# A change to a kernel

A Trainium2 kernel in Tile. Each change is traced through the code before it is run; then its result is given, and at the end why.

## The inputs

From the reference program:

~~~python
D_MODEL = 1024
BATCH = 1
SEQ = 2048
DEPTH = 1
CHUNK = 64
N_META = 16
N_MIXERS = 4
NORM_EPS = 1e-6
S5_GROUP = 16
S5_GROUPS = D_MODEL // S5_GROUP
S5_STATE = 64
S5_DT_MIN = 1e-3
S5_DT_MAX = 1e-1
RG_WIDTH = (4 * D_MODEL // 3) // 64 * 64
RG_BLOCKS = 16
RG_BLOCK = RG_WIDTH // RG_BLOCKS
RG_CONV = 4
RG_C = 8.0
SB_HEADS = 16
SB_HEAD_DIM = D_MODEL // SB_HEADS
SB_QBLOCK = 128
HG_HEADS = 8
HG_HEAD_DIM = D_MODEL // HG_HEADS
HG_BLOCK = math.gcd(CHUNK, N_META)
D_FF = (8 * D_MODEL // 3 + 127) // 128 * 128
FFN_CONV = 3
kernel_name = 'hybrid_streaming_encoder'
_first_inputs = setup_inputs
_narrow_inputs = setup_inputs
~~~

The reference program's inputs, by name, type and shape:

~~~text
x: float32 [1, 2048, 1024]
meta_tokens: float32 [16, 1024]
norm_mix: float32 [1, 1024]
norm_ffn: float32 [1, 1024]
s5_w_in: float32 [1, 1024, 1024]
s5_lam_re: float32 [1, 64, 64]
s5_lam_im: float32 [1, 64, 64]
s5_log_dt: float32 [1, 64]
s5_b_re: float32 [1, 64, 64, 16]
s5_b_im: float32 [1, 64, 64, 16]
s5_c_re: float32 [1, 64, 16, 64]
s5_c_im: float32 [1, 64, 16, 64]
s5_d: float32 [1, 1024]
s5_w_glu: float32 [1, 1024, 2048]
rg_w_in: float32 [0, 1024, 2688]
rg_conv_w: float32 [0, 4, 1344]
rg_conv_b: float32 [0, 1344]
rg_w_a: float32 [0, 16, 84, 84]
rg_b_a: float32 [0, 1344]
rg_w_i: float32 [0, 16, 84, 84]
rg_b_i: float32 [0, 1344]
rg_lambda: float32 [0, 1344]
rg_w_out: float32 [0, 1344, 1024]
sb_w_qkv: float32 [0, 1024, 3072]
sb_q_norm: float32 [0, 64]
sb_k_norm: float32 [0, 64]
sb_w_out: float32 [0, 1024, 1024]
hg_w_in: float32 [0, 1024, 4096]
hg_gamma: float32 [1, 1024]
hg_o_norm: float32 [0, 1024]
hg_w_out: float32 [0, 1024, 1024]
ffn_w_up: float32 [1, 1024, 5632]
ffn_conv_w: float32 [1, 3, 5632]
ffn_conv_b: float32 [1, 5632]
ffn_w_down: float32 [1, 2816, 1024]
~~~

## The kernel

This version passes the check below. Parts that the changes do not touch are left out, as marked.

~~~python
import itertools
import math
from contextlib import ExitStack
import concourse.bass as bass
import concourse.tile as tile
from concourse import mybir
from concourse.masks import make_identity
from concourse._compat import with_exitstack
F16 = mybir.dt.float16
F32 = mybir.dt.float32
AF = mybir.ActivationFunctionType
ALU = mybir.AluOpType
P = 128
D = 1024
DK = 8
T = 16
NCB = 8
G = 8
FF = 2816
NF = 22
EPS = 1e-6
WS = 16.0
YS = 0.25
GS = 64.0
AS = 1.0 / 16.0
def _split(v, bits):
    m, e = math.frexp(v)
    return math.ldexp(math.floor(m * 2.0 ** bits), e - bits)
TWO_PI = 2.0 * math.pi
# ... lines 30 to 32 left out
RND = 1.5 * 2.0 ** 23
PI_IN = 3.1415925
@with_exitstack
def tile_kernel(ctx: ExitStack, tc: tile.TileContext, x, meta, norm_mix, norm_ffn, w_in, lam_re, lam_im, log_dt,
                b_re, b_im, c_re, c_im, d_skip, w_glu, w_up, conv_w, conv_b, w_down, out):
    nc = tc.nc
    V, A, PE, PO, SY = nc.vector, nc.scalar, nc.tensor, nc.gpsimd, nc.sync
    x3 = x[0].rearrange("(k t) d -> t k d", t=T)
    o3 = out[0].rearrange("(k t) d -> t k d", t=T)
    const = ctx.enter_context(tc.tile_pool(name="const", bufs=1))
    dram = ctx.enter_context(tc.tile_pool(name="dram", bufs=1, space=bass.MemoryType.DRAM))
    ident = const.tile([P, P], F32, name="ident")
    make_identity(nc, ident)
    mhalf = const.tile([P, 1], F32, name="mhalf")
    V.memset(mhalf, -0.5)
    gains = const.tile([P, 16], F32, name="gains")
    cwt = const.tile([P, 4, 44], F32, name="cwt")
    yd = dram.tile([T, P, D], F32, name="yd")
    ymd = dram.tile([P, 2, NCB], F32, name="ymd")
    h1d = dram.tile([T, P, D], F32, name="h1d")
    hd = [dram.tile([8, 64, 28 * P], F16, name=f"hd{i}") for i in range(2)]
    def rstd_of(pool, ss, n, nm):
        ms = pool.tile([P, 1], F32, tag="ms", bufs=4, name=f"ms{nm}")
        PO.tensor_scalar(ms[:n], ss[:n], 1.0 / D, EPS, op0=ALU.mult, op1=ALU.add)
        r = pool.tile([P, 1], F32, tag="rs", bufs=4, name=f"rs{nm}")
        PO.tensor_tensor(r[:n], ms[:n], mhalf[:n], op=ALU.pow)
        return r
    def mm3(ps, sh, sl, mh, ml, first, last):
        PE.matmul(out=ps, lhsT=sh, rhs=mh, start=first, stop=False)
        PE.matmul(out=ps, lhsT=sh, rhs=ml, start=False, stop=False)
        PE.matmul(out=ps, lhsT=sl, rhs=mh, start=False, stop=last)
    ctx.enter_context(tc.manual_schedule())
    psum = ctx.enter_context(tc.tile_pool(name="psum", bufs=2, space=bass.MemoryType.PSUM))
    cl = ctx.enter_context(ExitStack())
    big = cl.enter_context(tc.tile_pool(name="big", bufs=1))
    gl = cl.enter_context(tc.tile_pool(name="gl", bufs=1))
    wg, yT, gps, wg_eng = [], {}, {}, [PO]
    def alloc_wg():
        wg.extend(big.tile([P, DK, 2 * D], F16, tag=f"big{i}", name=f"wg{i}") for i in range(2))
    def split_wg(i, pool, tag, bufs):
        dk, hh = divmod(i, 2)
        cs_ = slice(D * hh, D * hh + D)
        st = pool.tile([P, D], F32, tag=tag, bufs=bufs, name=f"gst{dk}_{hh}")
        PO.dma_start(out=st, in_=w_glu[0, dk * P:(dk + 1) * P, cs_])
        yield
        if wg_eng[0] is V:
            V.tensor_scalar(wg[0][:, dk, cs_], st, GS, None, op0=ALU.mult)
            V.scalar_tensor_tensor(wg[1][:, dk, cs_], st, GS, wg[0][:, dk, cs_], op0=ALU.mult, op1=ALU.subtract)
        else:
            A.activation(st, st, AF.Copy, scale=GS)
            A.copy(wg[0][:, dk, cs_], st)
            PO.tensor_tensor(wg[1][:, dk, cs_], st, wg[0][:, dk, cs_], op=ALU.subtract)
    yts = {}
    def tile_of_step(n):
        return n // 2 + 8 * (n % 2)
    def load_y(t, tile_of, d0=0, d1=DK):
        yts[t] = tile_of("yt", [P, D], F32, f"yt{t}_{d0}")
        SY.dma_start(out=yts[t][:, 0:P * (d1 - d0)], in_=yd[tile_of_step(t), :, P * d0:P * d1])
    def prep_y(t, tile_of, d0=0, d1=DK, eng=A):
        w = P * (d1 - d0)
        if t not in yT:
            yT[t] = gl.tile([P, 2, DK, P], F16, tag="yT", bufs=2, name=f"yT_{t}")
        yt = yts.pop(t)
        yh = [tile_of("yh", [P, D], F16, f"yh{t}_{d0}_{i}") for i in range(2)]
        if eng is A:
            A.activation(yh[0][:, 0:w], yt[:, 0:w], AF.Copy, scale=YS)
        else:
            V.tensor_scalar(yh[0][:, 0:w], yt[:, 0:w], YS, None, op0=ALU.mult)
        V.scalar_tensor_tensor(yh[1][:, 0:w], yt[:, 0:w], YS, yh[0][:, 0:w], op0=ALU.mult, op1=ALU.subtract)
        for i in range(2):
            SY.dma_start_transpose(out=yT[t][:, i, d0:d1], in_=yh[i][:, 0:w])
    def glu_mm(t, d0=0, d1=DK):
        if t not in gps:
            tags = ("u", "u", "v", "v") if t % 2 == 0 else ("t", "t", "y", "y")
            gps[t] = [psum.tile([P, 512], F32, tag=tags[i], name=f"g{t}_{i}") for i in range(4)]
        for dk in range(d0, d1):
            for (a, b) in ((0, 0), (0, 1), (1, 0)):
                for o in range(4):
                    PE.matmul(out=gps[t][o], lhsT=yT[t][:, a, dk], rhs=wg[b][:, dk, 512 * o:512 * o + 512],
                              start=(dk == 0 and a + b == 0), stop=(dk == DK - 1 and a == 1))
    with ExitStack() as c2:
        ld = c2.enter_context(tc.tile_pool(name="ld", bufs=2, side="right"))
        s5 = c2.enter_context(tc.tile_pool(name="s5", bufs=1, side="right"))
        hnT = [big.tile([P, DK, T, P], F16, tag=f"big{i}", name=f"hnT{i}") for i in range(2)]
        hmT = [big.tile([P, DK, T], F16, name=f"hmT{i}") for i in range(2)]
        hl = s5.tile([P, 2, 2, D], F16, tag="yf", name="hl")
        junk = s5.tile([P, D], F32, tag="Toep", name="junk")
        xslots = {}
        def load_x(r, eng):
            if r == T:
                xt = s5.tile([P, D], F32, tag="tmp", name="xm")
            elif r < 3 or r >= 13:
                tag, bufs = (("S", 2), ("S", 2), ("Z", 1))[r if r < 3 else r - 13]
                xt = s5.tile([P, D], F32, tag=tag, bufs=bufs, name=f"xt{r}")
            else:
                if r % 2:
                    tag, bufs = (("Win", 1), ("CA", 2), ("CA", 2), ("U", 2), ("U", 2))[(r - 3) // 2]
                    xslots[r // 2] = s5.tile([P, 2, D], F32, tag=tag, bufs=bufs, name=f"xs{r}")
                xt = xslots[(r - 1) // 2 if r % 2 == 0 else r // 2][:, 1 - r % 2]
            n = P if r < T else T
            eng.dma_start(out=xt[:n], in_=x3[T - 1 - r] if r < T else meta)
            return xt
        def norm_a(r, xt):
            n = P if r < T else T
            ss = ld.tile([P, 1], F32, tag="ss", bufs=4, name=f"ss{r}")
            A.activation(junk[:n], xt[:n], AF.Square, accum_out=ss[:n])
            return rstd_of(ld, ss, n, f"a{r}")
        def norm_b(r, xt, rs):
            n = P if r < T else T
            hi, lo = hl[:n, r % 2, 0], hl[:n, r % 2, 1]
            A.activation(hi, xt[:n], AF.Copy, scale=rs[:n])
            V.scalar_tensor_tensor(lo, xt[:n], rs[:n], hi, op0=ALU.mult, op1=ALU.subtract)
            for t, s in zip(hnT if r < T else hmT, (hi, lo)):
                SY.dma_start_transpose(out=t[:, :, r, :] if r < T else t, in_=s)
        NG = NCB * G
        pre = s5.tile([P, NG, T + 1], F32, name="pre")
        pim = s5.tile([P, NG, T + 1], F32, name="pim")
        coef = s5.tile([P, 4, NG], F32, name="coef")
        asc = s5.tile([P, 7, 2, 32], F32, name="asc")
        sgn = const.tile([P, 1], F32, name="sgn")
        eye = const.tile([P, T], F32, name="eye")
        ddg = s5.tile([P, NCB, T], F32, name="ddg")
        def setup_load():
            gst = ld.tile([16, P], F32, tag="gst", bufs=1, name="gst")
            SY.dma_start(out=gst[0:8], in_=norm_mix[0].rearrange("(a p) -> a p", p=P))
            SY.dma_start(out=gst[8:16], in_=norm_ffn[0].rearrange("(a p) -> a p", p=P))
            return gst
        def setup(gst):
            tg = psum.tile([P, 512], F32, tag="t", name="tg")
            PE.transpose(out=tg[:, 0:16], in_=gst, identity=ident[:16, :16])
            V.tensor_scalar(gains[:, 0:8], tg[:, 0:8], WS, None, op0=ALU.mult)
            V.tensor_copy(gains[:, 8:16], tg[:, 8:16])
        def zero_kd():
            zero = ld.tile([P, 7 * T], F32, tag="zero", bufs=1, name="zero")
            V.memset(zero, 0.0)
            for i in range(2):
                SY.dma_start(out=kd[i].rearrange("h g x -> (h g) x")[:, 0:7 * T], in_=zero)
        def params():
            V.memset(sgn[0:64], 1.0)
            V.memset(sgn[64:128], -1.0)
            lst = ld.tile([64, 2, 2, 64], F32, tag="lst", bufs=1, name="lst")
            for i, l in enumerate((lam_re, lam_im)):
                for c in range(2):
                    A.dma_start(out=lst[:, i, c], in_=l[0])
            ldt = ld.tile([64, 1], F32, tag="ldt", bufs=1, name="ldt")
            A.dma_start(out=ldt, in_=log_dt.rearrange("a g -> g a"))
            def tmp(nm):
                t = ld.tile([P, NG], F32, tag=f"q_{nm}", bufs=1, name=f"q_{nm}")
                return t
            ee, mag, n, s, hs, co, abm = (tmp(v) for v in ("ee", "mag", "n", "s", "hs", "co", "abm"))
            V.memset(ee, math.e)
            dt = ld.tile([64, 1], F32, tag="dt", bufs=1, name="dt")
            yield
            PO.tensor_tensor(dt, ee[:64, 0:1], ldt, op=ALU.pow)
            yield
            zst = ld.tile([64, 2, 2, 64], F32, tag="zst", bufs=1, name="zst")
            V.tensor_scalar(zst, lst, dt, None, op0=ALU.mult)
            yield
            lam = ld.tile([P, 4, NG], F32, tag="lam", bufs=1, name="lam")
            tl = psum.tile([P, 4, NG], F32, tag="t", name="tl")
            for j, src in enumerate((lst, zst)):
                for i in range(2):
                    PE.transpose(out=tl[:, 2 * j + i], in_=src[:, i].rearrange("g c p -> g (c p)"),
                                 identity=ident[:64, :64])
            V.tensor_copy(lam, tl)
            lr, li, z, an = (lam[:, i] for i in range(4))
            dcol = ld.tile([P, NCB], F32, tag="dcol", bufs=1, name="dcol")
            SY.dma_start(out=dcol, in_=d_skip[0].rearrange("(cb c) -> c cb", c=P))
            yield
            for i in range(16):
                PO.tensor_tensor(mag[:, 4 * i:4 * i + 4], ee[:, 4 * i:4 * i + 4], z[:, 4 * i:4 * i + 4], op=ALU.pow)
                if i % 2:
                    yield
            V.tensor_reduce(eye, ident.rearrange("p (g h) -> p h g", h=T), axis=mybir.AxisListType.X, op=ALU.add)
            V.tensor_scalar(n, an, 1.0 / TWO_PI, RND, op0=ALU.mult, op1=ALU.add)
            V.tensor_tensor(ddg, dcol.unsqueeze(2).to_broadcast([P, NCB, T]),
                            eye.unsqueeze(1).to_broadcast([P, NCB, T]), op=ALU.mult)
            V.tensor_scalar(n, n, -RND, None, op0=ALU.add)
            for cst in (CW1, CW2, CW3):
                V.scalar_tensor_tensor(an, n, -cst, an, op0=ALU.mult, op1=ALU.add)
            V.tensor_scalar(an, an, PI_IN, -PI_IN, op0=ALU.min, op1=ALU.max)
            yield
            A.activation(s, an, AF.Sin)
            A.activation(hs, an, AF.Sin, scale=0.5)
            den, t1, t2, cr, ci = (tmp(v) for v in ("den", "t1", "t2", "cr", "ci"))
            V.memset(pre[:, :, 0], 1.0)
# ... lines 219 to 235 left out
            V.tensor_tensor(t1, t1, t2, op=ALU.add)
            V.tensor_tensor(s, s, co, op=ALU.subtract)
            V.tensor_tensor(cr, t1, den, op=ALU.mult)
            V.tensor_tensor(ci, s, den, op=ALU.mult)
            V.tensor_copy(coef[:, 0], cr)
            V.tensor_scalar(coef[:, 1], ci, sgn, -1.0, op0=ALU.mult, op1=ALU.mult)
            V.tensor_scalar(coef[:, 2], cr, sgn, -1.0, op0=ALU.mult, op1=ALU.mult)
            V.tensor_copy(coef[:, 3], ci)
            yield
            m = 1
            while m < T:
# ... lines 247 to 250 left out
                w = [s5.tile([P, 2, NG, 8], F32, tag="wit", bufs=2, name=f"pw{m}_{i}") for i in range(2)]
# ... lines 252 to 255 left out
                V.tensor_tensor(w[3][:, :, :m], pim[:, :, a_], cr_, op=ALU.mult)
                V.tensor_tensor(pre[:, :, b_], w[0][:, :, :m], w[1][:, :, :m], op=ALU.subtract)
                V.tensor_tensor(pim[:, :, b_], w[2][:, :, :m], w[3][:, :, :m], op=ALU.add)
                m *= 2
                yield
            ta = psum.tile([P, 512], F32, tag="t", name="ta")
            for i, t in enumerate((pre, pim)):
                for e in range(2):
                    PE.matmul(out=ta[64 * e:64 * e + 64, 32 * i:32 * i + 32], lhsT=ident[:, 0:64],
                              rhs=t.rearrange("p (q e) t -> p e q t", e=2)[:, e, :, T], start=True, stop=True)
            V.tensor_copy(asc[:, 0].rearrange("p a b -> p (a b)"), ta[:, 0:64])
            yield
            for l in range(6):
                r0, i0 = asc[:, l, 0], asc[:, l, 1]
                t3 = ld.tile([P, 32], F32, tag="t3", bufs=1, name=f"t3_{l}")
                t4 = ld.tile([P, 32], F32, tag="t4", bufs=1, name=f"t4_{l}")
                V.tensor_tensor(t3, r0, r0, op=ALU.mult)
                V.tensor_tensor(t4, i0, i0, op=ALU.mult)
                V.scalar_tensor_tensor(asc[:, l + 1, 1], r0, 2.0, i0, op0=ALU.mult, op1=ALU.mult)
                V.tensor_tensor(asc[:, l + 1, 0], t3, t4, op=ALU.subtract)
                if l % 2:
                    yield
        kd = [dram.tile([T, G, 23 * T], F32, name=f"kd{i}") for i in range(2)]
        ud = [dram.tile([T, P, P + 1], F32, name=f"ud{i}") for i in range(3)]
        wv = w_in[0].rearrange("(dk p) n -> p dk n", p=P)
        wt, U = {}, {}
        def load_win(cb):
            if 0 < cb < 3:
                st = s5.tile([P, DK, P], F32, tag="wit", bufs=2, name=f"wst{cb}")
            else:
                st = ld.tile([P, DK, P], F32, tag="wst", bufs=1, name=f"wst{cb}")
            SY.dma_start(out=st, in_=wv[:, :, cb * P:(cb + 1) * P])
            return st
        def split_win(cb, st):
            wp = ld.tile([P, 2, DK, 16, 8], F16, tag="win", bufs=3, name=f"win{cb}")
            ws = [wp[:, i] for i in range(2)]
            for dk in range(DK):
                src = st[:, dk].rearrange("p (g h) -> p h g", h=16)
                A.activation(ws[0][:, dk], src, AF.Copy, scale=gains[:, dk:dk + 1])
                V.scalar_tensor_tensor(ws[1][:, dk], src, gains[:, dk:dk + 1], ws[0][:, dk], op0=ALU.mult,
                                       op1=ALU.subtract)
                yield
            wt[cb] = [t.rearrange("p dk h g -> p dk (h g)") for t in ws]
        um = {}
        ump = {}
        def emit_u_meta(cbs):
            ps = psum.tile([P, len(cbs), T], F32, tag="t", name=f"um{cbs[0]}")
            for i, cb in enumerate(cbs):
                wh, wl = wt[cb]
                for dk in range(DK):
                    mm3(ps[:, i], wh[:, dk], wl[:, dk], hmT[0][:, dk], hmT[1][:, dk], dk == 0, dk == DK - 1)
                ump[cb] = ps[:, i]
        def evict_u_meta(cb):
            um[cb] = s5.tile([P, T], F32, tag="um", bufs=3, name=f"ums{cb}")
            A.activation(um[cb], ump.pop(cb)[:, ::-1], AF.Copy, scale=1.0 / WS)
# ... lines 311 to 313 left out
        def emit_u(cb, q, part=None, w=1, tag=0, dks=range(DK)):
            wh, wl = wt[cb]
            if (cb, q) not in ups:
                ups[cb, q] = psum.tile([P, 4, P], F32, tag=utags[tag], name=f"u{cb}_{q}")
            ps = ups[cb, q]
            r = slice(0, 4) if part is None else slice(part, part + w)
            rr = slice(4 * q + r.start, 4 * q + r.stop)
            for dk in dks:
                mm3(ps[:, r], wh[:, dk], wl[:, dk], hnT[0][:, dk, rr], hnT[1][:, dk, rr], dk == 0, dk == DK - 1)
        def evict_u(cb, q):
            if cb not in um:
                if cb not in ump:
                    emit_u_meta([cb])
                evict_u_meta(cb)
            tag = "us" if cb > 2 or len(done) > 11 else ("us", "us", "sta", "stb")[len(done) % 4]
            us = s5.tile([P, 4, P + 1], F32, tag=tag, bufs=2 if tag == "us" else 1, name=f"us{cb}_{q}")
            PO.tensor_copy(us[:, :, 0:1], um[cb][:, 4 * q:4 * q + 4].unsqueeze(2))
            A.activation(us[:, :, 1:P + 1], ups.pop((cb, q)), AF.Copy, scale=1.0 / WS)
            SY.dma_start(out=ud[cb % 3][4 * q:4 * q + 4].rearrange("r c k -> c r k"), in_=us)
            done.add((cb, q))
        def load_u(cb):
            U[cb] = s5.tile([P, 2, G, P + 1], F32, tag="U", bufs=2, name=f"U{cb}")
            for f in range(2):
                SY.dma_start(out=U[cb][:, f], in_=ud[cb % 3][8 * f:8 * f + 8].rearrange(
                    "r (h g) k -> (r h) g k", g=G))
        Win, CA, Toep, Bb, Z, S, WI, CS, KS = {}, {}, {}, {}, {}, {}, {}, {}, {}
        def load_bc(cb, eng=PO):
            gs = slice(G * cb, G * cb + G)
            xs = []
            for i in range(2):
                t = s5.tile([P, G, T], F32, tag=f"X{i}", name=f"X{i}_{cb}")
                for c, b in enumerate((b_re, b_im) if i == 0 else (b_im, b_re)):
                    eng.dma_start(out=t[64 * c:64 * c + 64], in_=b[0, gs].rearrange("g p h -> p g h"))
                xs.append(t)
            ct = s5.tile([P, 3, 64], F32, tag="ct", name=f"ct{cb}")
            for i, cc in enumerate((c_re, c_im, c_re)):
                eng.dma_start(out=ct[:, i], in_=cc[0, gs].rearrange("g h p -> (g h) p"))
            return xs, ct
        def gen_b(cb, xs):
            gs = slice(G * cb, G * cb + G)
            cf = [coef[:, i, gs].unsqueeze(2).to_broadcast([P, G, T]) for i in range(4)]
            bb = s5.tile([P, G + 1, T], F32, tag="bb", bufs=2, name=f"bb{cb}")
            bs = s5.tile([P, G, T], F32, tag="bs", name=f"bs{cb}")
            t1 = s5.tile([P, G, T], F32, tag="bt1", name=f"bt1_{cb}")
            t2 = s5.tile([P, G, T], F32, tag="bt2", name=f"bt2_{cb}")
# ... lines 359 to 366 left out
            yield
            V.tensor_tensor(bs, t1, t2, op=ALU.subtract)
            yield
            Bb[cb] = bb
            WI[cb] = []
            sh = [P, G, 8, T]
            for f in range(2):
                wit = s5.tile([P, G, 8, T], F32, tag="wit", bufs=2, name=f"wit{cb}_{f}")
                tm = s5.tile([P, G, 8, T], F32, tag="tmp", name=f"wtm{cb}_{f}")
# ... lines 376 to 385 left out
        def transp(cb):
            win = s5.tile([P, 2, G, P], F32, tag="Win", name=f"Win{cb}")
            for f in range(2):
                for gq in range(2):
                    pt = psum.tile([P, 4, P], F32, tag="t", name=f"wt{cb}_{f}_{gq}")
                    for i in range(4):
                        PE.transpose(out=pt[:, i], in_=WI[cb][f][:, 4 * gq + i].rearrange("p a b -> p (a b)"),
                                     identity=ident)
                    A.copy(win[:, f, 4 * gq:4 * gq + 4], pt)
            Win[cb] = win
        def transp_c(cb, ct):
            pc = psum.tile([P, 2, P], F32, tag="t", name=f"pc{cb}")
            for i in range(2):
                PE.transpose(out=pc[:, i], in_=ct[:, i:i + 2].rearrange("p a b -> p (a b)"), identity=ident)
            cs = s5.tile([P, 2, G, T], F32, tag="cs", name=f"cs{cb}")
            A.activation(cs[:, 0].rearrange("p a b -> p (a b)"), pc[:, 0], AF.Copy, scale=sgn)
            A.activation(cs[:, 1].rearrange("p a b -> p (a b)"), pc[:, 1], AF.Copy, scale=-1.0)
            CS[cb] = cs
        def gen_c(cb):
            cs = CS[cb]
            ca = s5.tile([P, G, T + 1, T], F32, tag="CA", bufs=2, name=f"CA{cb}")
            sh = [P, 4, T + 1, T]
            for gh in range(2):
                g4 = slice(4 * gh, 4 * gh + 4)
                gg = slice(G * cb + 4 * gh, G * cb + 4 * gh + 4)
                tm = s5.tile([P, 4, T + 1, T], F32, tag="tmp", name=f"ctm{cb}_{gh}")
# ... lines 412 to 420 left out
        def emit_k(cb):
            ca = CA[cb]
            kp = psum.tile([P, 2, 256], F32, tag="t", name=f"kp{cb}")
# ... lines 424 to 434 left out
            ks = s5.tile([P, 2, 256], F32, tag="ks", name=f"ks{cb}")
            A.copy(ks, kp)
            k_ = kd[cb % 2]
            for i in range(4):
                SY.dma_start(out=k_.rearrange("h (b i) x -> i h b x", i=4)[i, :, :, 7 * T:],
                             in_=ks[32 * i:32 * i + 16])
        def load_toep(cb):
            k_ = kd[cb % 2]
            tp = s5.tile([P, G, 256], F32, tag="Toep", name=f"Toep{cb}")
            for r in range(8):
                SY.dma_start(out=tp[16 * r:16 * r + 16], in_=k_[:, :, 16 * r:16 * r + 256])
            Toep[cb] = tp
        def emit_v(cb, tag="v"):
            s = s5.tile([P, 4, 2, P], F32, tag="S", bufs=2, name=f"S{cb}")
            for q2 in range(2):
                vp = psum.tile([P, 2, 2, P], F32, tag=tag, name=f"vp{cb}_{q2}")
                for q in range(2):
                    for c in range(2):
                        for f in range(2):
                            for e in range(2):
                                g = 4 * q2 + 2 * q + e
                                PE.matmul(out=vp[64 * e:64 * e + 64, q, c],
                                          lhsT=Win[cb][:, f, g, 64 * c:64 * c + 64], rhs=U[cb][:, f, g, 0:P],
                                          start=(f == 0), stop=(f == 1))
                A.copy(s[:, 2 * q2:2 * q2 + 2].rearrange("p a b c -> p (a b c)"),
                       vp.rearrange("p a b c -> p (a b c)"))
            S[cb] = s
        def cstep(cb, l, dst, src, n, nm):
# ... lines 463 to 465 left out
            ta = s5.tile([P, 4, 2, 64], F32, tag="sta", name=f"sta{nm}")
            tb = s5.tile([P, 4, 2, 64], F32, tag="stb", name=f"stb{nm}")
            V.tensor_tensor(ta[:, :, :, :n], s[:, :, :, src], fr, op=ALU.mult)
            V.tensor_tensor(tb[:, :, :, :n], s[:, :, :, src], fi, op=ALU.mult)
            yield
            V.tensor_tensor(s[:, :, :, dst], s[:, :, :, dst], ta[:, :, :, :n], op=ALU.add)
            yield
            V.tensor_tensor(s[:, :, 0, dst], s[:, :, 0, dst], tb[:, :, 1, :n], op=ALU.subtract)
            V.tensor_tensor(s[:, :, 1, dst], s[:, :, 1, dst], tb[:, :, 0, :n], op=ALU.add)
            yield
        def scan(cb):
# ... lines 477 to 489 left out
        def emit_z(cb):
            z = s5.tile([P, G, P], F32, tag="Z", name=f"Z{cb}")
            for c in range(2):
                for e in range(2):
                    SY.dma_start(out=z.rearrange("p (q e) k -> p e q k", e=2)[64 * c:64 * c + 64, e],
                                 in_=S[cb][64 * e:64 * e + 64, :, c])
            Z[cb] = z
        def emit_y(cb, mid=None):
            u, tp, ca, z = U[cb], Toep[cb], CA[cb], Z[cb]
            mp = psum.tile([P, 2], F32, tag="y", name=f"mp{cb}")
# ... lines 500 to 506 left out
            mf = s5.tile([P, 2], F32, tag="mf", name=f"mf{cb}")
            A.activation(mf, mp, AF.Gelu_apprx_tanh)
            A.dma_start(out=ymd[:, :, cb], in_=mf)
            yf = s5.tile([P, T, G, T], F32, tag="yf", name=f"yf{cb}")
            for gp in range(4):
                yp = psum.tile([P, 2, 256], F32, tag="y", name=f"yp{cb}_{gp}")
# ... lines 513 to 524 left out
        def drive(*gens):
            gens = list(gens)
            while gens:
                for g in list(gens):
                    if next(g, 0) == 0:
                        gens.remove(g)
        cst = s5.tile([44, 4, P], F32, tag="ks", name="cst")
        def load_cst():
            for i in range(4):
                src = conv_w[0, i] if i < 3 else conv_b[0]
                SY.dma_start(out=cst[:, i], in_=src.rearrange("(a p) -> a p", p=P))
# ... lines 536 to 604 left out
        tcv = psum.tile([P, 4, 44], F32, tag="t", name="tcv")
# ... lines 606 to 611 left out
        NY = (5, 7)
        def s5_tile(kind, shape, dt, nm):
            if kind == "yt" and nm == "yt0_0":
                return ld.tile(shape, dt, tag="wst", bufs=1, name=nm)
            tag, bufs = ("us", 2) if kind == "yh" else ("U", 2) if nm[2] == "1" else ("S", 2)
            return s5.tile(shape, dt, tag=tag, bufs=bufs, name=nm)
        def wg_load(i):
            wgs.append(split_wg(i, ld, "win", 3))
            next(wgs[i])
        def wg_split(i0, i1, eng=PO):
            for i in range(i0, i1):
                wg_eng[0] = eng
                next(wgs[i], 0)
                if i + 3 < 16:
                    wg_load(i + 3)
# ... lines 627 to 630 left out
            def uq(i, dks=range(DK)):
                if i < len(take):
                    emit_u(*take[i], dks=dks)
                    if DK - 1 in dks:
                        evict_u(*take[i])
# ... lines 636 to 644 left out
                wn += 1
            if p:
                emit_y(p - 1)
            if pen:
                fills.append(prep_y(0, s5_tile, 0, NY[0]) for _ in range(1))
            fills = itertools.chain(*fills)
            for _ in range(4):
                next(fills)
            drive(fills, scan(p))
            transp_c(p + 1, ct)
            uq(0)
            load_u(p + 1)
            emit_k(p)
            uq(1)
            load_toep(p)
            emit_z(p)
            transp(p + 1)
            uq(2, range(0, 4))
            if pen:
                wg_split(0, 3)
            emit_v(p + 1, "t" if pen else "v")
            if p + 2 < NCB:
                bcn = load_bc(p + 2)
            uq(2, range(4, DK))
            uq(3)
        p = NCB - 1
        drive(gen_c(p))
        emit_k(p)
        glu_mm(0, 0, 1)
        wg_split(3, 6)
        drive(scan(p))
        emit_y(p - 1)
        load_toep(p)
        emit_z(p)
        glu_mm(0, 1, 3)
        load_y(1, s5_tile, 0, NY[1])
        load_y(0, s5_tile, NY[0], NY[1])
        wg_split(6, 12, V)
        emit_y(p)
        glu_mm(0, 3, NY[0])
        prep_y(1, s5_tile, 0, NY[1], V)
        prep_y(0, s5_tile, NY[0], NY[1], V)
        wg_split(12, 16, V)
    hc2 = ctx.enter_context(tc.tile_pool(name="hc2", bufs=1, side="right"))
    hc = [hc2.tile([P, 28, 8, 64], F16, name=f"hc{i}") for i in range(2)]
    m2T = hc2.tile([P, DK, 4], F16, name="m2T")
    fw = ctx.enter_context(tc.tile_pool(name="fw", bufs=1, side="right"))
    NP = NF // 2
    units, loads, users = [], [], {}
    for kb_ in range(2):
        ms_ = range(2 * NP)
        seq_ = [(0, 1), (0, 2)] + [(1, 1), (1, 2)] * (kb_ == 0)
        for m in ms_:
            seq_ += [(m, i) for i in (1, 2, 6, 7, 4, 5, 3) if (m, i) not in seq_]
        units += [("u", kb_, m, i) for m, i in seq_]
        units += [("d", 2 * kb_ + r, f, n2) for r in range(2) for f in range(NF) for n2 in range(2)]
    for k, x_, m, i in units:
        need = [("d", x_, m)] if k == "d" else [("u", x_, m, 0)] + [("u", x_, m, 1)] * (i not in (1, 2))
        for l in need:
            users[l] = (k, x_, m, i)
            if l not in loads:
                loads.append(l)
    wst, wc, wtmp, ring = {}, {}, {}, {}
    pos = {"load": 0, "unit": 0}
    uindex = {u: i for i, u in enumerate(units)}
    NR = 10
    NW = 3
    def w_load():
        if pos["load"] < len(loads):
            l = loads[pos["load"]]
            t = wst[l] = fw.tile([P, D], F32, tag="wst", bufs=NW, name=f"fst{pos['load']}")
            if l[0] == "u":
                m, ab = divmod(l[2], 2)
                c = 2 * m + NF * ab + l[3]
                SY.dma_start(out=t.rearrange("p (dk n) -> p dk n", n=P),
                             in_=w_up[0].rearrange("(dk p) n -> p dk n", p=P)[:, :, c * P:(c + 1) * P])
            else:
                SY.dma_start(out=t, in_=w_down[0, l[2] * P:(l[2] + 1) * P])
            pos["load"] += 1
    def w_unit():
        n = pos["unit"]
        if n >= len(units):
            return
        pos["unit"] += 1
        k, x_, m, i = units[n]
        if k == "u":
            st = [wst[l] for l in (("u", x_, m, 0), ("u", x_, m, 1)) if l in wst]
            lo_, hi_ = slice(0, 512), slice(512, 1024)
            if i == 6:
                tm = wtmp[x_, m] = ring[0].tile([P, 512], F32, tag="wtmp", bufs=1, name=f"wtmp{n}")
                PO.tensor_tensor(tm, st[1][:, lo_], st[0][:, lo_], op=ALU.subtract)
                PO.tensor_tensor(st[1][:, lo_], st[1][:, hi_], st[1][:, lo_], op=ALU.subtract)
                PO.tensor_tensor(st[0][:, lo_], st[1][:, lo_], st[0][:, lo_], op=ALU.add)
                PO.tensor_tensor(st[0][:, hi_], st[0][:, hi_], st[0][:, lo_], op=ALU.subtract)
            src = {1: (0, lo_), 2: (0, hi_), 6: (0, lo_), 7: (1, lo_), 4: (0, hi_), 3: (1, hi_)}.get(i)
            src = wtmp.pop((x_, m)) if i == 5 else st[src[0]][:, src[1]]
        else:
            src = wst["d", x_, m][:, 512 * i:512 * i + 512]
        sl_ = n % NR
        w = wc[units[n]] = (fw if sl_ < 4 else ring[0]).tile([P, 2, 512], F16, tag=f"wc{sl_}", bufs=1, name=f"wc{n}")
        A.activation(w[:, 0], src, AF.Copy, scale=GS)
        V.scalar_tensor_tensor(w[:, 1], src, GS, w[:, 0], op0=ALU.mult, op1=ALU.subtract)
        for l in [l for l in wst if users[l] == units[n]]:
            del wst[l]
            w_load()
    def w_units(upto):
        while pos["unit"] <= upto:
            if pos["unit"] >= len(units):
                return
            w_unit()
    with ExitStack() as c3:
        gp = c3.enter_context(tc.tile_pool(name="gp", bufs=2, side="right"))
        x2 = {}
        def load_x2(t):
            if t < T:
                x2[t] = gp.tile([P, D], F32, tag="x2", name=f"x2_{t}")
                PO.dma_start(out=x2[t], in_=x3[tile_of_step(t)])
        hns = {}
        def split2(dst, src):
            A.copy(dst[:, 0], src)
            V.tensor_tensor(dst[:, 1], src, dst[:, 0], op=ALU.subtract)
        def glu_post(t):
            pt, h1 = gps.pop(t), x2.pop(t)
            j, odd = divmod(t, 2)
            sg = gp.tile([P, D], F32, tag="sg", bufs=1, name=f"sg{t}")
            ss = gp.tile([P, 1], F32, tag="ss", name=f"ss2_{t}")
            for o in range(2):
                cs_ = slice(512 * o, 512 * o + 512)
                A.activation(sg[:, cs_], pt[2 + o], AF.Sigmoid, scale=1.0 / (GS * YS))
                V.scalar_tensor_tensor(sg[:, cs_], pt[o], 1.0 / (GS * YS), sg[:, cs_], op0=ALU.mult, op1=ALU.mult)
                V.tensor_tensor(h1[:, cs_], sg[:, cs_], h1[:, cs_], op=ALU.add)
            SY.dma_start(out=h1d[tile_of_step(t)], in_=h1)
            A.activation(sg, h1, AF.Square, accum_out=ss)
            rs = rstd_of(gp, ss, P, f"b{t}")
            hn = hns[t] = gp.tile([P, D], F32, tag="hn", name=f"hn{t}")
            V.scalar_tensor_tensor(hn, h1, rs, gfr, op0=ALU.mult, op1=ALU.mult)
            n = 20 if odd else 8
            hl = gp.tile([P, 2, n, P], F16, tag=f"hl{odd}", bufs=1, name=f"hl{t}")
            hf = hl.rearrange("p a n c -> p a (n c)")
            lo_, hi_ = slice(0, 512), slice(512, 1024)
            if odd:
                hp = hns.pop(t - 1)
                hns.pop(t)
                V.tensor_tensor(sg[:, lo_], hn[:, lo_], hn[:, hi_], op=ALU.add)
                V.tensor_tensor(hn[:, lo_], hp[:, lo_], hn[:, lo_], op=ALU.subtract)
                V.tensor_tensor(hp[:, lo_], sg[:, lo_], hp[:, lo_], op=ALU.subtract)
                V.tensor_tensor(hp[:, hi_], hp[:, hi_], hp[:, lo_], op=ALU.subtract)
                split2(hf[:, :, 0:512], sg[:, lo_])
                split2(hf[:, :, 512:1536], hn)
# ... lines 794 to 801 left out
        ytm, xm = (gp.tile(sh, F32, tag=nm, bufs=1, name=nm) for sh, nm in (([P, 2, DK], "ytm"), ([16, P], "xm")))
        def meta_load():
            for b in range(2):
                for tt in range(2):
                    SY.dma_start(out=ytm[64 * b:64 * b + 64, tt],
                                 in_=ymd.rearrange("(i t h) b cb -> b t i h cb", t=2, h=16)[b, tt])
            SY.dma_start(out=xm, in_=meta[14:16].rearrange("t (c p) -> (t c) p", p=P))
        def glu_meta():
            ym = gp.tile([P, DK, 2, 2], F16, tag="ym", bufs=1, name="ym")
            ytr = ytm.rearrange("p t c -> p c t")
            A.activation(ym[:, :, 0], ytr, AF.Copy, scale=YS)
            V.scalar_tensor_tensor(ym[:, :, 1], ytr, YS, ym[:, :, 0], op0=ALU.mult, op1=ALU.subtract)
            pm = psum.tile([P, 16, 4], F32, tag="u", name="gm")
            for o in range(16):
# ... lines 816 to 821 left out
            px = psum.tile([P, 16], F32, tag="v", name="pxm")
            PE.transpose(out=px, in_=xm, identity=ident[:16, :16])
            gm = gp.tile([P, 16, 4], F32, tag="gms", bufs=1, name="gms")
            A.activation(gm, pm, AF.Copy, scale=1.0 / (GS * YS))
            gs = gp.tile([P, 16, 2], F32, tag="gss", bufs=1, name="gss")
            V.tensor_tensor(gs, gm[:, :, 0:2], gm[:, :, 2:4], op=ALU.add)
            hm = gp.tile([P, DK, 2], F32, tag="hm", bufs=1, name="hm")
            sq = gp.tile([P, DK, 2], F32, tag="sq", bufs=1, name="sqm")
            A.activation(sq, gs[:, 8:16], AF.Sigmoid)
            V.tensor_tensor(hm, gs[:, 0:8], sq, op=ALU.mult)
            V.tensor_tensor(hm, hm, px.rearrange("p (t c) -> p c t", t=2), op=ALU.add)
            V.tensor_tensor(sq, hm, hm, op=ALU.mult)
            sm = gp.tile([P, 2], F32, tag="sm", bufs=1, name="sm")
            V.tensor_reduce(sm, sq.rearrange("p c t -> p t c"), axis=mybir.AxisListType.X, op=ALU.add)
            return hm, sm
        def glu_meta2(hm, sm):
            one = gp.tile([P, P], F32, tag="sg", bufs=1, name="one")
            V.memset(one, 1.0)
            pr = psum.tile([P, 2], F32, tag="t", name="prm")
            PE.matmul(out=pr, lhsT=one, rhs=sm, start=True, stop=True)
            rm = gp.tile([P, 2], F32, tag="rm", bufs=1, name="rm")
            V.tensor_scalar(rm, pr, 1.0 / D, EPS, op0=ALU.mult, op1=ALU.add)
            PO.tensor_tensor(rm, rm, mhalf.to_broadcast([P, 2]), op=ALU.pow)
            V.tensor_tensor(hm, hm, rm.unsqueeze(1).to_broadcast([P, DK, 2]), op=ALU.mult)
            V.tensor_tensor(hm, hm, gains[:, 8:16].unsqueeze(2).to_broadcast([P, DK, 2]), op=ALU.mult)
            A.copy(m2T[:, :, 0:2], hm)
            V.tensor_tensor(m2T[:, :, 2:4], hm, m2T[:, :, 0:2], op=ALU.subtract)
        def gp_tile(kind, shape, dt, nm):
            return gp.tile(shape, dt, tag=kind, name=nm)
        gfr = gp.tile([P, D], F32, tag="gfr", bufs=1, name="gfr")
        PO.dma_start(out=gfr, in_=norm_ffn.to_broadcast([P, D]))
        for t in range(2):
            load_y(t, gp_tile, NY[1], DK)
        load_x2(0)
        load_x2(1)
        for t in range(2):
            glu_mm(t, NY[0] * (1 - t), NY[1])
        for t in range(2):
            prep_y(t, gp_tile, NY[1], DK)
        load_y(2, gp_tile)
        for t in range(2):
            glu_mm(t, NY[1], DK)
        prep_y(2, gp_tile)
        load_y(3, gp_tile)
        meta_load()
        glu_post(0)
        for t in range(1, T):
            if t + 1 < T:
                load_x2(t + 1)
                if t > 1:
                    prep_y(t + 1, gp_tile)
                    if t + 2 < T:
                        load_y(t + 2, gp_tile)
            if t == 4:
                glu_meta2(*ms)
            if t == 3:
                ms = glu_meta()
            if t == T - 1:
                w_units(3)
            glu_post(t)
            if t + 1 < T:
                glu_mm(t + 1)
            if t == T - 2:
                for _ in range(NW):
                    w_load()
    cl.close()
    fa = ctx.enter_context(tc.tile_pool(name="fa", bufs=1))
    fp = ctx.enter_context(tc.tile_pool(name="fp", bufs=2, side="right"))
    ring[0] = fp
    act = fa.tile([P, NF, T, 64], F32, name="act")
    act16 = act.rearrange("p f a b -> p f (a b)").bitcast(F16).rearrange("p f (i n) -> p f i n", i=2)
    halo = fa.tile([P, 44, 2], F32, name="halo")
    BLK = {1: 0, 2: 4, 6: 20, 5: 8, 7: 12, 4: 16, 3: 24}
    tagc = itertools.cycle("uuvvtt")
    bank, hus, t8s, pms = {}, {}, {}, {}
    LU, LD = 7, 5
    queue, clock = {}, [0]
    def later(d, fn):
        queue.setdefault(clock[0] + d, []).append(fn)
    def tick():
        clock[0] += 1
        for fn in queue.pop(clock[0], []):
            fn()
    def halo_mm(w, k0, pm):
        w = w.rearrange("p a (dk n) -> p a dk n", n=P)
        for d in range(4):
            PE.matmul(out=pm, lhsT=w[:, 0, d], rhs=m2T[:, k0 + d], start=d == 0, stop=False)
        for d in range(4):
            PE.matmul(out=pm[:, 0:2], lhsT=w[:, 1, d], rhs=m2T[:, k0 + d, 0:2], start=False, stop=d == 3)
    def conv(kb, m, e):
        n, ab = divmod(m, 2)
        f = 2 * n + e
        c = f + NF * ab
        hu = hus.pop((m, e))
        y = act[:, f] if ab == 0 else fp.tile([P, T, 64], F32, tag="yb", name=f"y{kb}_{m}_{e}")
        A.activation(y, hu[:, 2:18], AF.Identity, bias=cwt[:, 3, c:c + 1], scale=cwt[:, 2, c:c + 1])
        A.copy(hu[:, 0:2, 1:64], hu[:, 16:18, 0:63])
        if kb == 0:
            PO.tensor_copy(halo[:, c], hu[:, 16:18, 63])
        def taps():
            V.scalar_tensor_tensor(y, hu[:, 1:17], cwt[:, 1, c:c + 1], y, op0=ALU.mult, op1=ALU.add)
            V.scalar_tensor_tensor(y, hu[:, 0:16], cwt[:, 0, c:c + 1], y, op0=ALU.mult, op1=ALU.add)
            if ab:
                V.scalar_tensor_tensor(y, act[:, f], AS, y, op0=ALU.mult, op1=ALU.mult)
        later(1, taps)
        if ab == 0:
            later(2, lambda: A.activation(y, y, AF.Silu))
        else:
            yf_ = y.rearrange("p a b -> p (a b)")
            later(3, lambda: A.copy(act16[:, f, 0], yf_))
            later(4, lambda: V.tensor_tensor(act16[:, f, 1], yf_, act16[:, f, 0], op=ALU.subtract))
    def up(kb, m, i):
        w = wc.pop(("u", kb, m, i))
        pb = bank[m, i] = psum.tile([P, 8, 64], F32, tag=next(tagc), name=f"p{kb}_{m}_{i}")
        w4 = w.rearrange("p a (dk n) -> p a dk n", n=P)
        for d in range(4):
            b = BLK[i] + d
            mm3(pb, w4[:, 0, d], w4[:, 1, d], hc[0][:, b], hc[1][:, b], d == 0, d == 3)
        n, ab = divmod(m, 2)
        if i == 1:
            for e in range(2):
                hus[m, e] = fp.tile([P, 18, 64], F32, tag=f"hu{e}", name=f"hu{kb}_{m}_{e}")
        h0, h1 = hus.get((m, 0)), hus.get((m, 1))
        a_, b_ = slice(2, 10), slice(10, 18)
        if i == 1:
            A.copy(h0[:, a_], pb)
        elif i == 6:
            V.tensor_tensor(h1[:, a_], pb, h0[:, a_], op=ALU.add)
            V.tensor_tensor(h0[:, a_], bank[m, 2], h0[:, a_], op=ALU.add)
        elif i == 7:
            V.tensor_tensor(h1[:, b_], pb, h1[:, a_], op=ALU.add)
        elif i == 4:
            V.tensor_tensor(h0[:, b_], pb, h1[:, b_], op=ALU.add)
        elif i == 5:
            for s_ in (a_, b_):
                V.tensor_tensor(h1[:, s_], pb, h1[:, s_], op=ALU.add)
        elif i == 3:
            V.tensor_tensor(h1[:, a_], pb, h1[:, a_], op=ALU.add)
        if kb == 0:
            if i in (1, 5):
                pms[m, i] = psum.tile([P, 8], F32, tag="y", name=f"pm{m}_{i}")
            if i == 1:
                halo_mm(w, 0, pms[m, 1][:, 0:4])
            elif i == 2:
                halo_mm(w, 4, pms[m, 1][:, 4:8])
                ta = t8s[m] = fp.tile([P, 8], F32, tag="t8a", name=f"t8a{m}")
                A.copy(ta, pms.pop((m, 1)))
                q = fp.tile([P, 4], F32, tag="t4", name=f"t4a{m}")
                PO.tensor_tensor(q, ta[:, 0:4], ta[:, 4:8], op=ALU.add)
                PO.tensor_tensor(h0[:, 0:2, 0], q[:, 0:2], q[:, 2:4], op=ALU.add)
            elif i == 5:
                halo_mm(w, 0, pms[m, 5][:, 0:4])
                halo_mm(wc["u", kb, m, 3], 4, pms[m, 5][:, 4:8])
                ta = t8s.pop(m)
                tb = fp.tile([P, 8], F32, tag="t8b", name=f"t8b{m}")
                A.copy(tb, pms.pop((m, 5)))
                q = fp.tile([P, 4], F32, tag="t4", name=f"t4b{m}")
                PO.tensor_tensor(q, ta[:, 0:4], tb[:, 0:4], op=ALU.add)
                PO.tensor_tensor(q, q, tb[:, 4:8], op=ALU.add)
                PO.tensor_tensor(h1[:, 0:2, 0], q[:, 0:2], q[:, 2:4], op=ALU.add)
        elif i == 1:
            for e in range(2):
                PO.tensor_copy(hus[m, e][:, 0:2, 0], halo[:, 2 * n + NF * ab + e])
        if i == 4:
            conv(kb, m, 0)
        elif i == 3:
            conv(kb, m, 1)
    for kb in range(2):
        for u in [u for u in units if u[0] == "u" and u[1] == kb]:
            up(*u[1:])
            tick()
            w_units(uindex[u] + LU)
        if kb == 0:
            for b0, b1 in ((0, 8), (8, 12), (20, 24), (12, 16), (16, 20), (24, 28)):
                for i in range(2):
                    SY.dma_start_transpose(out=hc[i][:, b0:b1].rearrange("p b j k -> p b (j k)"),
                                           in_=hd[i].rearrange("j k c -> (j k) c")[:, P * b0:P * b1])
        for r in range(2):
            x_ = 2 * kb + r
            po = [psum.tile([P, 512], F32, tag="uuvvttyy"[i], name=f"po{x_}_{i}") for i in range(8)]
            hr = {}
            def load_hr(t4):
                j0 = 8 * r + 2 * t4
                hr[t4] = fp.tile([P, D], F32, tag=("yb", "yb", "hu0", "hu1")[t4], name=f"hr{x_}_{t4}")
                for jj in range(2):
                    PO.dma_start(out=hr[t4][64 * jj:64 * jj + 64], in_=h1d[j0 + jj, 64 * kb:64 * kb + 64])
            def down_mm(f, t4, n2):
                w = wc["d", x_, f, n2]
                cs_ = slice(P * (4 * r + t4), P * (4 * r + t4 + 1))
                mm3(po[2 * t4 + n2], act16[:, f, 0, cs_], act16[:, f, 1, cs_], w[:, 0], w[:, 1], f == 0, f == NF - 1)
            for f in range(NF - 2):
                tick()
                w_units(uindex["d", x_, f, 1] + LD)
                if f == 4:
                    for t4 in range(4):
                        load_hr(t4)
                for t4 in range(4):
                    for n2 in range(2):
                        down_mm(f, t4, n2)
            w_units(uindex["d", x_, NF - 1, 1] + LD)
            for t4 in range(4):
                for n2 in range(2):
                    for f in range(NF - 2, NF):
                        down_mm(f, t4, n2)
            for t4 in range(4):
                j0 = 8 * r + 2 * t4
                h = hr.pop(t4)
                for n2 in range(2):
                    cs_ = slice(512 * n2, 512 * n2 + 512)
                    V.scalar_tensor_tensor(h[:, cs_], po[2 * t4 + n2], 1.0 / (GS * AS), h[:, cs_], op0=ALU.mult,
                                           op1=ALU.add)
                for jj in range(2):
                    A.dma_start(out=o3[j0 + jj, 64 * kb:64 * kb + 64], in_=h[64 * jj:64 * jj + 64])
_INS = ['x', 'meta_tokens', 'norm_mix', 'norm_ffn', 's5_w_in', 's5_lam_re', 's5_lam_im', 's5_log_dt', 's5_b_re',
        's5_b_im', 's5_c_re', 's5_c_im', 's5_d', 's5_w_glu', 'ffn_w_up', 'ffn_conv_w', 'ffn_conv_b', 'ffn_w_down']
_OUTS = [((1, 2048, 1024), 'float32')]
def kernel(**inputs):
    import numpy as _np
    import concourse.bacc as _bacc
    import concourse.tile as _tile
    from concourse import mybir as _mybir
    from concourse.bass_utils import run_bass_kernel_spmd as _run
    nc = _bacc.Bacc("TRN2", target_bir_lowering=False, num_devices=1)
    arrays, args = {}, []
    for name in _INS:
        a = _np.ascontiguousarray(inputs[name])
        arrays[f"in_{name}_dram"] = a
        args.append(nc.dram_tensor(f"in_{name}_dram", a.shape, _mybir.dt.from_np(a.dtype), kind="ExternalInput").ap())
    for i, (shape, dtype) in enumerate(_OUTS):
        dt = _mybir.dt.from_np(_np.dtype(dtype))
        args.append(nc.dram_tensor(f"out_{i}_dram", shape, dt, kind="ExternalOutput").ap())
# ... lines 1053 to 1058 left out
~~~

## The check

Each version is built for the chip and then run in the instruction-level simulator with its race detector on. The run must end, and the outputs must be finite and agree with the reference within bounds. A version can fail by a data race, a semaphore race, a deadlock, NaN or inf, wrong values, a read of memory that it has not written, or a refusal by the build. The simulator fills memory that was never written with NaN and refuses most reads of bytes that still belong to an earlier tile. Tile gives a tile its slot at its first write; tiles of one tag take their slots in the order in which the code first writes them, while other ready work may be reordered; a deadlock over slots is found when the kernel is built.

## Change 1, to the kernel above

~~~diff
--- before.py
+++ after.py
@@ -150,7 +150,7 @@
         coef = s5.tile([P, 4, NG], F32, name="coef")
         asc = s5.tile([P, 7, 2, 32], F32, name="asc")
         sgn = const.tile([P, 1], F32, name="sgn")
-        eye = const.tile([P, T], F32, name="eye")
+        eye = s5.tile([P, T], F32, name="eye")
         ddg = s5.tile([P, NCB, T], F32, name="ddg")
         def setup_load():
             gst = ld.tile([16, P], F32, tag="gst", bufs=1, name="gst")
@@ -707,8 +707,8 @@
     wst, wc, wtmp, ring = {}, {}, {}, {}
     pos = {"load": 0, "unit": 0}
     uindex = {u: i for i, u in enumerate(units)}
-    NR = 10
-    NW = 3
+    NR = 9
+    NW = 4
     def w_load():
         if pos["load"] < len(loads):
             l = loads[pos["load"]]
@@ -894,7 +894,7 @@
     BLK = {1: 0, 2: 4, 6: 20, 5: 8, 7: 12, 4: 16, 3: 24}
     tagc = itertools.cycle("uuvvtt")
     bank, hus, t8s, pms = {}, {}, {}, {}
-    LU, LD = 7, 5
+    LU, LD = 6, 5
     queue, clock = {}, [0]
     def later(d, fn):
         queue.setdefault(clock[0] + d, []).append(fn)
@@ -923,13 +923,13 @@
             V.scalar_tensor_tensor(y, hu[:, 0:16], cwt[:, 0, c:c + 1], y, op0=ALU.mult, op1=ALU.add)
             if ab:
                 V.scalar_tensor_tensor(y, act[:, f], AS, y, op0=ALU.mult, op1=ALU.mult)
-        later(1, taps)
+        later(2, taps)
         if ab == 0:
-            later(2, lambda: A.activation(y, y, AF.Silu))
+            later(3, lambda: A.activation(y, y, AF.Silu))
         else:
             yf_ = y.rearrange("p a b -> p (a b)")
-            later(3, lambda: A.copy(act16[:, f, 0], yf_))
-            later(4, lambda: V.tensor_tensor(act16[:, f, 1], yf_, act16[:, f, 0], op=ALU.subtract))
+            later(4, lambda: A.copy(act16[:, f, 0], yf_))
+            later(5, lambda: V.tensor_tensor(act16[:, f, 1], yf_, act16[:, f, 0], op=ALU.subtract))
     def up(kb, m, i):
         w = wc.pop(("u", kb, m, i))
         pb = bank[m, i] = psum.tile([P, 8, 64], F32, tag=next(tagc), name=f"p{kb}_{m}_{i}")
@@ -964,7 +964,7 @@
                 halo_mm(w, 0, pms[m, 1][:, 0:4])
             elif i == 2:
                 halo_mm(w, 4, pms[m, 1][:, 4:8])
-                ta = t8s[m] = fp.tile([P, 8], F32, tag="t8a", name=f"t8a{m}")
+                ta = t8s[m] = fp.tile([P, 8], F32, tag="t8a", bufs=1, name=f"t8a{m}")
                 A.copy(ta, pms.pop((m, 1)))
                 q = fp.tile([P, 4], F32, tag="t4", name=f"t4a{m}")
                 PO.tensor_tensor(q, ta[:, 0:4], ta[:, 4:8], op=ALU.add)
@@ -973,7 +973,7 @@
                 halo_mm(w, 0, pms[m, 5][:, 0:4])
                 halo_mm(wc["u", kb, m, 3], 4, pms[m, 5][:, 4:8])
                 ta = t8s.pop(m)
-                tb = fp.tile([P, 8], F32, tag="t8b", name=f"t8b{m}")
+                tb = fp.tile([P, 8], F32, tag="t8b", bufs=1, name=f"t8b{m}")
                 A.copy(tb, pms.pop((m, 5)))
                 q = fp.tile([P, 4], F32, tag="t4", name=f"t4b{m}")
                 PO.tensor_tensor(q, ta[:, 0:4], tb[:, 0:4], op=ALU.add)
~~~

### Trace

1. The hunks, in order.
   - `eye` moves from pool `const` to pool `s5`: 64 bytes, with the lifetime of `c2`.
   - `NR` 10→9 and `NW` 3→4: the `wc` ring and its tags, the bufs of `wst`, and the number of initial loads.
   - `LU` 7→6: how far units are prepared ahead of `up`.
   - Conv delays: taps 1→2, Silu 2→3, copy 3→4, subtract 4→5. These touch `hu`, `yb`, `act` and `act16`.
   - `t8a` goes from the pool default of 2 bufs to `bufs=1`.
   - `t8b` likewise goes to `bufs=1`.

2. `eye`: is it used after `s5` closes? It is written by `V.tensor_reduce(eye, ident...)` in `params` and read in the `ddg` product, both inside `c2`. No printed line names it later. emit_k and emit_y are partly left out, but they also run inside `c2`. That move closes.

3. `wc` ring, up phase: does a slot get rewritten while its unit is still to be read? After `up` of unit n, `w_units(n + 6)` writes unit n+6 into slot (n+6)%9, last held by unit n-3. That unit's matmuls are already issued. At `i == 5`, `halo_mm(wc["u", kb, m, 3]...)` reads unit n+1, which is prepared. First trip: `w_units(3)` fills slots 0..3, all in `fw`, before `ring[0]` is set. After `up` of unit 0, units 4, 5 and 6 follow in `fp`. The claim holds.

4. `wc` ring, down phase. For f below 20, with k the index of `(f, 1)`, units reach k+5 and the oldest one needed is k-1, so 7 are live. At the end, `w_units(uindex["d", x_, NF - 1, 1] + LD)` reaches k+5 while f = 20 needs k-3. That is 9 live units on 9 slots. Slot (k+5)%9 belonged to k-4, which is f = 19, n2 = 1, and its matmuls were issued in the loop. It fits exactly.

5. `wst` with 4 bufs. Initial loads in first-need order for kb 0 are u(0,0), u(1,0), u(0,1), u(1,1). Unit `(0, 6)` needs `st[1]`, which is u(0,1), and it is loaded. After `(0, 3)` two entries go and u(2,0) and u(2,1) are loaded. If u(2,1) takes u(1,0)'s slot, its SY DMA waits for `(1, 3)`, and the preparation of that unit needs no later SY transfer. No cycle arises here.

6. Space after `cl.close()`, in bytes per partition, padded to 32:
   - `const` without `eye`: 512+32+64+704+32 = 1344.
   - `hc2`: 57344+64 = 57408.
   - `fw`: 4×4096+4×2048 = 24576.
   - `fa`: 90112+352 = 90464.
   - `fp`: `wc` 5×2048 = 10240, `wtmp` 2048, `yb` 8192, `hu0` and `hu1` 18432, `t8a` and `t8b` 64, `t4` 64, giving 39040.

   The total is 212832. The Trainium skill, on the SBUF page, gives about 208 KiB usable, which is 212992. It fits with next to nothing to spare, on printed tiles only.

7. Space during `c3`: `const` 1344, `big` 66048, `gl` 8192, `hc2` 57408, `fw` 24576, and the printed `gp` tiles about 52740, sum to roughly 210300. glu_post and glu_meta are partly left out. The printed lines leave over 2 KiB.

8. Conv delays: can a late step meet a reused tile? `tick()` follows each `up`, so `later(2, taps)` runs after the next `up`. `conv(kb, m, 1)` comes at the last unit of m, so its taps run after `(m+1, 1)` or, for m = 0 in kb 0, after `(1, 6)`. `hu1` has two slots, and the reuse two m later comes after that. Silu of `(0, 1)` is issued after `(1, 7)`, while the taps that read that `act` follow `conv(0, 1, 1)`. The order is kept.

9. Conv delays, end of a kb. The last conv, m = 21 and e = 1, is at clock c. Its own tick is c+1; the ticks at f = 0..3 are c+2..c+5, so the subtract is issued at f = 3. `load_hr` takes `yb`, `hu0` and `hu1` at f = 4. `act16` of f = 20 and 21 is read only after the loop. Nothing overtakes.

10. `t8a` with one slot: how many are live at once? The tile is first written at `i == 2` by `A.copy(ta, pms.pop((m, 1)))`. It is kept in `t8s[m]` and last read at `i == 5` by `PO.tensor_tensor(q, ta[:, 0:4], tb[:, 0:4], op=ALU.add)`. For kb 0, `seq_ = [(0, 1), (0, 2)] + [(1, 1), (1, 2)] * (kb_ == 0)`. The units therefore run (0,1), (0,2), (1,1), (1,2), (0,6), (0,7), (0,4), (0,5), (0,3). So `t8a0` is written at the second `up`, `t8a1` at the fourth, and `t8a0` is still to be read at the eighth.

11. Does the second write wait for something behind it? The copy into `t8a1` needs the only slot, which is free after the PO add at (0,5). That add reads `tb`, written by `A.copy(tb, pms.pop((m, 5)))`, which stands later in the Scalar engine's stream than the `t8a1` copy. The kernel is under `manual_schedule`, and the Trainium skill, on the PSUM page, calls the ScalarE queue strict FIFO. The copy of `t8a1` waits for the add, and the add waits for an instruction behind that copy.

12. Could reordering on the Scalar engine free it? The add at (0,5) is itself the first write of `t4b0`, tag `t4`. The tiles of that tag are first written in code order: `t4a0` at (0,2), `t4a1` at (1,2), `t4b0` at (0,5). The first write of `t4a1` reads `t8a1`. So `t8a1` waits for the release of `t8a0`, which needs `t4b0`, which follows `t4a1`, which needs `t8a1`. The cycle closes on every order of other work.

13. `t8b` with one slot: each is written and read within one `i == 5` branch. `t8b1` waits for the PO reads of `t8b0`, which stand earlier. Alone it is harmless.

14. Weighing: the rings, conv delays and `eye` hold. The space sum is thin but closes on the printed tiles. The `t8a` cycle is certain at m = 0 and 1 of kb 0. The forecast is that the build finds a slot deadlock there, before any value is computed; a refusal for space is the smaller alternative.

Verdict before the run: it deadlocks (chance of passing: 3 in 100).

### Result

The version deadlocked.

~~~text
DeadlockException: Deadlock detected!
Tile t8a1_7011 (needed by I-7012, InstTensorCopy from kernel.py::968) is waiting for a slot of tag 't8a' of pool 'fp' (bufs=1); all of that tag's slots are held by t8a0_6950.
Tile fst6_7122 (needed by I-7123, InstDMACopy from kernel.py::719) is waiting for a slot of tag 'wst' of pool 'fw' (bufs=4); all of that tag's slots are held by fst1_6830, fst3_6834, fst4_6986, fst5_6988.
Tile p0_0_5_7079 (needed by I-7080, InstMatmult from kernel.py::61) is waiting for a slot of tag 'u' of pool 'psum' (bufs=2); all of that tag's slots are held by p0_0_2_6929, p0_0_4_7059.
If the tiles on a line above must be live at the same time, raise bufs= for their tag or give some of them another tag.
  line 1053, in kernel: with _tile.TileContext(nc) as tc:
~~~

## Trying a fix

Steps 10 to 12 found it: `t8a1_7011`, I-7012, line 968, waits for `t8a0_6950`, set off by `bufs=1` on `t8a`. The `fst6_7122` and `p0_0_5_7079` lines stand behind that copy. `t8a` needs two slots; one `t4` slot repays the 32 bytes.

~~~diff
--- before.py
+++ after.py
@@ -965,7 +965,7 @@
             elif i == 2:
                 halo_mm(w, 4, pms[m, 1][:, 4:8])
-                ta = t8s[m] = fp.tile([P, 8], F32, tag="t8a", bufs=1, name=f"t8a{m}")
+                ta = t8s[m] = fp.tile([P, 8], F32, tag="t8a", name=f"t8a{m}")
                 A.copy(ta, pms.pop((m, 1)))
-                q = fp.tile([P, 4], F32, tag="t4", name=f"t4a{m}")
+                q = fp.tile([P, 4], F32, tag="t4", bufs=1, name=f"t4a{m}")
                 PO.tensor_tensor(q, ta[:, 0:4], ta[:, 4:8], op=ALU.add)
                 PO.tensor_tensor(h0[:, 0:2, 0], q[:, 0:2], q[:, 2:4], op=ALU.add)
@@ -976,5 +976,5 @@
                 tb = fp.tile([P, 8], F32, tag="t8b", bufs=1, name=f"t8b{m}")
                 A.copy(tb, pms.pop((m, 5)))
-                q = fp.tile([P, 4], F32, tag="t4", name=f"t4b{m}")
+                q = fp.tile([P, 4], F32, tag="t4", bufs=1, name=f"t4b{m}")
                 PO.tensor_tensor(q, ta[:, 0:4], tb[:, 0:4], op=ALU.add)
                 PO.tensor_tensor(q, q, tb[:, 4:8], op=ALU.add)
~~~

At most `t8a0` and `t8a1` are live together, so two slots break the cycle; `t8a2` follows the release of both. Each `t4` tile is written and fully read by PO within one branch, so one slot needs nothing later. The printed space total stays 212832. `wst`, nine `wc` slots and the later conv steps were only traced, not yet run to the end, and left-out lines could hide a second fault. Passing is likely. Chance of passing: 88 in 100.

The patched version passed the check.

The run confirms that two `t8a` slots clear the deadlock and that nine `wc` slots, four `wst` slots and the later conv steps pass; it was not run on a chip. The patch cures the fault. It gives up only the 32 bytes saved on `t8a`, and takes them from `t4` instead. `t8b` needs no mending: each is read within its own branch.

## Why change 1 failed

The deciding rule is Tile's: a tile takes its slot at its first write, and a slot is freed only after its tile's last use, here a read. A tag therefore needs as many slots as it has tiles that must be live at once. Before the change the pool default of 2 bufs in `fp` protected `t8a`, whose tiles of m = 0 and m = 1 overlap in kb 0.

On a chip. The build stops while the instructions are being ordered, so no program exists and nothing reaches a chip.

The trace in hindsight. The forecast was right, and steps 10 to 12 decided it.

Step 5 has a false supposition, "If u(2,1) takes u(1,0)'s slot". The loads are fst0 = u(0,0), fst1 = u(1,0), fst2 = u(0,1), fst3 = u(1,1). After (0,3), fst0 and fst2 go, so u(2,0) and u(2,1), fst4 and fst5, take those slots. The message lists fst1, fst3, fst4 and fst5 as held together. Its clause "its SY DMA waits for `(1, 3)`" is wrong too: u(1,0) is last read by unit (1,4), and only u(1,1) is read as late as (1,3).

The fit of step 6 is borne out: the patched version has the same printed total, 212832 bytes, because the second `t8a` slot is paid for by the dropped `t4` slot, and it passed. Step 7 leaned on left-out lines of glu_post and glu_meta; the pass shows that the space during `c3` suffices, not how much is left.

To carry over. When a tag loses slots, list the order in which its tiles are first written and the last read of each across interleaved iterations. Where a tile's first write stands before the last read of the tile whose slot it needs, check that this read does not depend on anything that an engine's order or a tag's order places behind that write.
